# A change to a kernel

A Trainium2 kernel in Tile. Each change is traced through the code before it is run; then its result is given, and at the end why.

## The inputs

From the reference program:

~~~python
D_MODEL = 1024
BATCH = 1
SEQ = 1024
DEPTH = 1
SB_HEADS = 8
SB_HEAD_DIM = 64
SB_WIDTH = SB_HEADS * SB_HEAD_DIM
Q_BLOCK = 128
CONV_GROUPS = 8
CONV_GROUP_DIM = 64
CONV_WIDTH = CONV_GROUPS * CONV_GROUP_DIM
CONV_KSIZE = 3
N_BRANCHES = 2
N_GROUPS = 4
EXPERTS_PER_GROUP = 8
N_EXPERTS = N_GROUPS * EXPERTS_PER_GROUP
TOP_K_IN_GROUP = 2
D_EXPERT = 256
NORM_EPS = 1e-6
IN_SIZES = (SB_WIDTH, SB_WIDTH, SB_WIDTH, CONV_WIDTH, CONV_WIDTH, CONV_WIDTH, D_MODEL, D_MODEL)
IN_PROJ_WIDTH = sum(IN_SIZES)
IN_SPLITS = tuple(int(s) for s in np.cumsum(IN_SIZES)[:-1])
kernel_name = "hybrid_stickbreak_shortconv_hmoe"
_drawn_inputs = setup_inputs
def setup_inputs(seed: int = 0) -> dict:
    key = jax.random.key(seed)
    ks = jax.random.split(key, 20)
    f32 = jnp.float32
    nrm = lambda k, shape, fan_in: jax.random.normal(k, shape, f32) * (fan_in ** -0.5)
    gain = lambda k, shape: 1.0 + 0.05 * jax.random.normal(k, shape, f32)
    return {
        "x": jax.random.normal(ks[0], (BATCH, SEQ, D_MODEL), f32),
        "norm_mix_g": gain(ks[1], (DEPTH, D_MODEL)),
        "w_in": nrm(ks[2], (DEPTH, D_MODEL, IN_PROJ_WIDTH), D_MODEL),
        "q_norm_g": gain(ks[3], (DEPTH, SB_HEAD_DIM)),
        "k_norm_g": gain(ks[4], (DEPTH, SB_HEAD_DIM)),
        "conv_w": nrm(ks[5], (DEPTH, CONV_KSIZE, CONV_WIDTH), CONV_KSIZE),
        "w_sb_branch": nrm(ks[6], (DEPTH, SB_WIDTH, D_MODEL), SB_WIDTH),
        "w_conv_branch": nrm(ks[7], (DEPTH, CONV_WIDTH, D_MODEL), CONV_WIDTH),
        "w_out": nrm(ks[8], (DEPTH, D_MODEL, D_MODEL), D_MODEL),
        "norm_ffn_g": gain(ks[9], (DEPTH, D_MODEL)),
        "w_router_group": nrm(ks[10], (DEPTH, D_MODEL, N_GROUPS), D_MODEL),
        "b_router_group": 0.01 * jax.random.normal(ks[11], (DEPTH, N_GROUPS), f32),
        "w_router_expert": nrm(ks[12], (DEPTH, D_MODEL, N_EXPERTS), D_MODEL),
        "b_router_expert": 0.01 * jax.random.normal(ks[13], (DEPTH, N_EXPERTS), f32),
        "w_gate_e": nrm(ks[14], (DEPTH, N_EXPERTS, D_MODEL, D_EXPERT), D_MODEL),
        "w_up_e": nrm(ks[15], (DEPTH, N_EXPERTS, D_MODEL, D_EXPERT), D_MODEL),
        "w_down_e": nrm(ks[16], (DEPTH, N_EXPERTS, D_EXPERT, D_MODEL), D_EXPERT),
    }
def setup_inputs(seed=0):
    import zlib
    import numpy as np
    out = dict(_drawn_inputs(seed))
    spreads = {}
    factors = {'q_norm_g': 2.741, 'k_norm_g': 3.267, 'b_router_group': 4.12, 'b_router_expert': 3.675}
    for name, (base, spread) in spreads.items():
        noise = np.random.default_rng([zlib.crc32(name.encode()), seed]).standard_normal(out[name].shape)
        drawn = base * np.exp(spread * noise) if base else spread * noise
        out[name] = __import__('jax').numpy.asarray(drawn.astype(out[name].dtype))
    for name, factor in factors.items():
        out[name] = (out[name] * factor).astype(out[name].dtype)
    return out
~~~

## The kernel

This version passes the check below.

~~~python
from contextlib import ExitStack
import concourse.bass as bass
import concourse.tile as tile
from concourse import mybir
from concourse._compat import with_exitstack
import concourse._compat as _compat
def _warn_once_fixed(msg, *args, **kwargs):
    pass
_compat.warn_once_per_call_stack = _warn_once_fixed
_compat.log.warn_once_per_call_stack = _warn_once_fixed
try:
    bass.log.warn_once_per_call_stack = _warn_once_fixed
except Exception:
    pass
F32 = mybir.dt.float32
F32R = mybir.dt.float32r
BF16 = mybir.dt.bfloat16
I32 = mybir.dt.int32
AF = mybir.ActivationFunctionType
OP = mybir.AluOpType
AX = mybir.AxisListType
D = 1024
N = 1024
NH = 8
DH = 64
NE = 32
DE = 256
EPS = 1e-6
SLOTS = 96
NEG = -1.0e30
@with_exitstack
def tile_hybrid_block(
    ctx: ExitStack,
    tc: tile.TileContext,
    x, norm_mix_g, w_in, q_norm_g, k_norm_g, conv_w, w_sb_branch, w_conv_branch,
    w_out, norm_ffn_g, w_router_group, b_router_group, w_router_expert,
    b_router_expert, w_gate_e, w_up_e, w_down_e, out,
):
    nc = tc.nc
    V, S, G, T, Y = nc.vector, nc.scalar, nc.gpsimd, nc.tensor, nc.sync
    ctx.enter_context(tc.manual_schedule())
    def pool(name, side="left", bufs=1, space=None):
        kw = dict(space=space) if space is not None else dict(reuse_waits="tile")
        return tc.alloc_tile_pool(name=name, bufs=bufs, side=side, **kw)
    consts = pool("consts")
    psum = pool("psum", space=bass.MemoryType.PSUM)
    dram = pool("dram", space=bass.MemoryType.DRAM)
    PS = psum.tile([128, 8, 512], F32, name="PS")
    h2d = dram.tile([N, D], F32, name="h2d")
    x2 = x.rearrange("b n d -> (b n) d")
    win = w_in[0]
    def mm(o, a, b, start, stop):
        T.matmul(o, a, b, start=start, stop=stop)
    def mm3(o, aH, aL, bH, bL, start, stop):
        mm(o, aH, bH, start, False)
        mm(o, aH, bL, False, False)
        mm(o, aL, bH, False, stop)
    def bcast_row(ap, n):
        return bass.AP(tensor=ap.tensor, offset=ap.offset, ap=[[0, 128], [1, n]])
    wp = pool("wp")
    WH = wp.tile([128, 3072], F32R, name="WH")
    WL = wp.tile([128, 3072], F32R, name="WL")
    WH3 = WH.rearrange("p (k j c) -> p k j c", k=8, j=3)
    WL3 = WL.rearrange("p (k j c) -> p k j c", k=8, j=3)
    brp = pool("brp", bufs=2)
    vtp = pool("vtp")
    VT0 = vtp.tile([128, 8, 2, 128], F32R, name="vt0")
    hTp = pool("hT")
    hH = hTp.tile([128, 8, N], F32R, name="hH")
    hL = hTp.tile([128, 8, N], F32R, name="hL")
    xp = pool("xp", side="right")
    XT = [xp.tile([128, D], F32, name=f"x{t}") for t in range(8)]
    XN = [xp.tile([128, D], F32, name=f"xn{t}") for t in range(2)]
    xsq = xp.tile([128, D], F32, name="xsq")
    Y.dma_start(XT[0], x2[0:128, :])
    jp = consts.tile([128, 256], F32, name="jp")
    G.iota(jp, pattern=[[1, 256]], base=0, channel_multiplier=-1, allow_small_or_imprecise_dtypes=True)
    for t in range(1, 8):
        G.dma_start(XT[t], x2[t * 128:(t + 1) * 128, :])
    identF = consts.tile([128, 128], F32, name="identF")
    V.tensor_scalar(identF, jp[:, 0:128], 0.0, None, op0=OP.is_equal)
    identR = consts.tile([128, 128], F32R, name="identR")
    V.tensor_copy(identR, identF)
    identB = consts.tile([128, 128], BF16, name="identB")
    V.tensor_copy(identB, identF)
    maskB = consts.tile([128, 256], BF16, name="maskB")
    V.tensor_scalar(maskB, jp, 0.0, NEG, op0=OP.is_ge, op1=OP.mult)
    beforeB = consts.tile([128, 128], BF16, name="beforeB")
    V.tensor_scalar(beforeB, jp[:, 0:128], 0.0, None, op0=OP.is_gt)
    onesB = consts.tile([128, 128], BF16, name="onesB")
    V.memset(onesB, 1.0)
    rows = consts.tile([28, 128], F32, name="rows")
    Y.dma_start(rows[0:8], norm_mix_g[0].rearrange("(k p) -> k p", p=128))
    Y.dma_start(rows[8:20], conv_w[0].rearrange("j (b c) -> (j b) c", c=128))
    Y.dma_start(rows[20:28], norm_ffn_g[0].rearrange("(k p) -> k p", p=128))
    gq = consts.tile([128, 2, DH], F32, name="gq")
    Y.dma_start(gq[:, 0], bcast_row(q_norm_g, DH))
    Y.dma_start(gq[:, 1], bcast_row(k_norm_g, DH))
    cols = consts.tile([128, 28], F32, name="cols")
    T.transpose(PS[:, 7, 0:28], rows, identF[0:28, 0:28])
    V.tensor_copy(cols, PS[:, 7, 0:28])
    g1 = cols[:, 0:8]
    gqk = consts.tile([128, DH], F32, name="gqk")
    V.scalar_tensor_tensor(gqk, gq[:, 0], DH ** -0.5, gq[:, 1], op0=OP.mult, op1=OP.mult)
    def cw(j, b):
        return cols[:, 8 + 4 * j + b:9 + 4 * j + b]
    nrA = consts.tile([128, 16], F32, name="nrA")
    nrM = consts.tile([128, 16], F32, name="nrM")
    def rsqrt(y, ss, n, count, V=V):
        m, a = nrM[:, :n], nrA[:, :n]
        V.tensor_scalar(m, ss, 1.0 / count, EPS, op0=OP.mult, op1=OP.add)
        V.tensor_scalar(y.bitcast(I32), m.bitcast(I32), -0.5, float(0x5F3759DF), op0=OP.mult, op1=OP.add)
        for _ in range(3):
            V.tensor_mul(a, y, y)
            if V is G:
                V.tensor_mul(a, a, m)
                V.tensor_scalar(a, a, -0.5, 1.5, op0=OP.mult, op1=OP.add)
                V.tensor_mul(y, a, y)
            else:
                V.scalar_tensor_tensor(a, a, -0.5, m, op0=OP.mult, op1=OP.mult)
                V.scalar_tensor_tensor(y, a, 1.5, y, op0=OP.add, op1=OP.mult)
    WR = {}
    def w3_load(idx, kk):
        base, i = (0, idx) if idx < 4 else (1536, idx - 4)
        r = brp.tile([128, 1024], F32, name="br")
        v = r[:, 0:768].rearrange("p (k j c) -> p k j c", k=2, j=3)
        for a in range(2):
            k = 2 * kk + a
            src = win[k * 128:(k + 1) * 128, base:base + 1536].rearrange("p (j c) -> p j c", j=3)
            Y.dma_start(v[:, a], src[:, :, i * 128:(i + 1) * 128])
        WR[idx, kk] = v
    def w3_split(idx, k):
        r = WR[idx, k // 2][:, k % 2]
        S.activation(WH3[:, k], r, AF.Copy, scale=g1[:, k:k + 1])
        V.scalar_tensor_tensor(WL3[:, k], r, g1[:, k:k + 1], WH3[:, k], op0=OP.mult, op1=OP.subtract)
        if k in (1, 3):
            w3_load(idx, k // 2 + 2)
    xss = xp.tile([128, 8], F32, name="xss")
    xrs = xp.tile([128, 8], F32, name="xrs")
    def norm1a(t):
        S.activation(xsq, XT[t], AF.Square, accum_out=xss[:, t:t + 1])
        rsqrt(xrs[:, t:t + 1], xss[:, t:t + 1], 1, D)
        V.tensor_scalar(XN[t % 2], XT[t], xrs[:, t:t + 1], None, op0=OP.mult)
    def norm1b(t):
        xn = XN[t % 2]
        pb = PS[:, 2 * (t % 2):2 * (t % 2) + 2, :].rearrange("p b (k c) -> p (b k) c", c=128)
        for k in range(8):
            T.transpose(pb[:, k], xn[:, k * 128:(k + 1) * 128], identF)
        tsl = slice(t * 128, (t + 1) * 128)
        S.activation(hH[:, :, tsl], pb, AF.Copy)
        V.tensor_sub(hL[:, :, tsl], pb, hH[:, :, tsl])
    ep = pool("ep")
    raw = ep.tile([128, 8, 256], F32, name="raw")
    qsq = ep.tile([128, 2, 256], F32, name="qsq")
    qss = ep.tile([128, 8, 4], F32, name="qss")
    qrs = ep.tile([128, 8, 4], F32, name="qrs")
    SETS = [ep.tile([128, 3, N], F32R, name=f"set{i}") for i in range(2)]
    VT = [VT0, ep.tile([128, 8, 2, 128], F32R, name="vt1")]
    ST = [ep.tile([128, 2, 384], F32R, name=f"st{i}") for i in range(2)]
    def qkv_gen(p, banks):
        vt = VT[p % 2]
        for t in range(8):
            b = banks[t % len(banks)]
            o = PS[:, b, 0:384]
            tsl = slice(t * 128, (t + 1) * 128)
            for k in range(8):
                mm3(o, hH[:, k, tsl], hL[:, k, tsl], WH[:, k * 384:(k + 1) * 384],
                    WL[:, k * 384:(k + 1) * 384], k == 0, k == 7)
                if t == 6 and k < 2:
                    w3_load(p + 1, k)
                if t == 7:
                    w3_split(p + 1, k)
                yield 0.49
            S.activation(raw[:, t], o[:, 0:256], AF.Copy)
            S.activation(qsq[:, t % 2], o[:, 0:256], AF.Square)
            pv = o[:, 256:384].rearrange("p (h d) -> p h d", h=2)
            vf = vt[:, t].rearrange("p h d -> p (h d)")
            vh = bass.AP(tensor=vf.tensor, offset=vf.offset, ap=[vf.ap[0], [192, 2], [1, 64]])
            vl = bass.AP(tensor=vf.tensor, offset=vf.offset + 64, ap=[vf.ap[0], [64, 2], [1, 64]])
            S.activation(vh, pv, AF.Copy)
            V.tensor_sub(vl, pv, vh)
            V.tensor_reduce(qss[:, t], qsq[:, t % 2].rearrange("p (g d) -> p g d", d=64), axis=AX.X, op=OP.add)
            if t % 2 == 1:
                h2_ = slice(t - 1, t + 1)
                rs = qrs[:, h2_].rearrange("p t g -> p (t g)")
                rsqrt(rs, qss[:, h2_].rearrange("p t g -> p (t g)"), 8, DH, G)
                rv = raw[:, h2_].rearrange("p t (g d) -> p (t g) d", d=64)
                G.tensor_mul(rv, rv, rs[:, :, None].to_broadcast([128, 8, 64]))
                for a in range(2):
                    qv = raw[:, t - 1 + a, 0:128].rearrange("p (g d) -> p g d", d=64)
                    G.tensor_mul(qv, qv, gqk[:, None, :].to_broadcast([128, 2, 64]))
            yield 0.0
    def prep_stage(h, bt):
        c = 64 * (h % 2)
        t0 = 2 * bt
        st = ST[bt % 2]
        qn = raw[:, t0:t0 + 2, c:c + 64]
        S.activation(st[:, :, 0:64], qn, AF.Copy)
        V.tensor_sub(st[:, :, 64:128], qn, st[:, :, 0:64])
        kn = raw[:, t0:t0 + 2, 128 + c:192 + c][:, :, None, :].to_broadcast([128, 2, 2, 64])
        kh = st[:, :, 128:256].rearrange("p t (u d) -> p t u d", u=2)
        kl = st[:, :, 256:384].rearrange("p t (u d) -> p t u d", u=2)
        S.activation(kh, kn, AF.Copy)
        V.tensor_sub(kl, kn, kh)
    def prep_tr(h, bt, a):
        st = ST[bt % 2]
        pb = PS[:, 7, 0:384].rearrange("p (j c) -> p j c", j=3)
        for j in range(3):
            T.transpose(pb[:, j].bitcast(F32R), st[:, a, j * 128:(j + 1) * 128], identR)
        tsl = slice((2 * bt + a) * 128, (2 * bt + a + 1) * 128)
        S.activation(SETS[h % 2][:, :, tsl], pb, AF.Copy)
    prepped = {}
    def pair_fill(p, main):
        ev = {}
        def at(i, f, *a):
            ev.setdefault(i, []).append((f, a))
        def prep_at(h, bt, i0, i1, i2):
            at(i0, prep_stage, h, bt)
            at(i1, prep_tr, h, bt, 0)
            at(i2, prep_tr, h, bt, 1)
            at(i2, prepped.__setitem__, (h, bt), True)
        h = 2 * p + 1
        if h > 0:
            prep_at(h, 0, 0, 3, 6)
            prep_at(h, 1, 4, 9, 12)
            prep_at(h, 2, 10, 15, 18)
            prep_at(h, 3, 16, 21, 24)
        h += 1
        if h < NH:
            prep_at(h, 0, 54, 57, 60)
            prep_at(h, 1, 58, 62, 65)
            prep_at(h, 2, 63, 67, 70)
            prep_at(h, 3, 78, 81, 83)
        i = 0
        for c in main:
            for f, a in ev.pop(i, []):
                f(*a)
                c += 0.1
            yield c
            i += 1
        while ev:
            for f, a in ev.pop(i, []):
                f(*a)
            yield 0.5
            i += 1
    def conv_gen(banks):
        rf = raw.rearrange("p t c -> p (t c)")
        cc, cu = rf[:, 0:N], rf[:, N:2 * N]
        vf = VT0.rearrange("p t h d -> p (t h d)")
        nb = 0
        for j in (1, 2, 0):
            for half in range(2):
                hs = slice(half * 512, (half + 1) * 512)
                ps = PS[:, banks[nb % len(banks)], :]
                nb += 1
                for k in range(8):
                    mm3(ps, WH3[:, k, j, :], WL3[:, k, j, :], hH[:, k, hs], hL[:, k, hs], k == 0, k == 7)
                    yield 0.65
                if j == 1:
                    S.activation(cc[:, hs], ps, AF.Copy)
                elif j == 2:
                    V.tensor_mul(cu[:, hs], cc[:, hs], ps)
                else:
                    V.tensor_mul(cc[:, hs], cc[:, hs], ps)
                    S.activation(vf[:, hs], cc[:, hs], AF.Copy)
                    V.tensor_sub(vf[:, N + half * 512:N + (half + 1) * 512], cc[:, hs], vf[:, hs])
                yield 0.0
            if j == 2:
                conv_taps(V, cc, cu, 0)
    def conv_taps(E, y, cu, b):
        E.tensor_scalar(y, cu, cw(2, b), None, op0=OP.mult)
        E.scalar_tensor_tensor(y[:, 1:N], cu[:, 0:N - 1], cw(1, b), y[:, 1:N], op0=OP.mult, op1=OP.add)
        E.scalar_tensor_tensor(y[:, 2:N], cu[:, 0:N - 2], cw(0, b), y[:, 2:N], op0=OP.mult, op1=OP.add)
    class Fill:
        def __init__(self):
            self.q = []
            self.debt = 0.0
        def add(self, g):
            self.q.append(g)
        def run(self, cost):
            self.debt += cost
            while self.q and self.debt > 0:
                try:
                    self.debt -= next(self.q[0])
                except StopIteration:
                    self.q.pop(0)
            if not self.q:
                self.debt = 0.0
        def drain(self):
            while self.q:
                for _ in self.q[0]:
                    pass
                self.q.pop(0)
            self.debt = 0.0
        def until(self, cond):
            while self.q and not cond():
                self.run(max(0.01, 0.01 - self.debt))
    fill = Fill()
    def att_units(h):
        us = []
        for i in range(4):
            w = [256, 512, 256, 512][i]
            cm = 1 if i >= 2 else 0
            for c in range(cm, -1, -1):
                us.append((h, i, c, w if c == cm else 512, c == cm))
        return us
    state = {"sp": 0, "n": 0}
    def s1(n, u):
        h, i, c, w, diag = u
        st = SETS[h % 2]
        z = PS[:, 0:2, 0:w]
        for j in range(2):
            t = 2 * i + j
            zj = z[:, j]
            qs = st[:, 0, t * 128:(t + 1) * 128]
            for v in range(2):
                mm(zj, qs, st[:, 1 + v, 512 * c:512 * c + w], v == 0, v == 1 and not diag)
            if diag:
                if j == 0:
                    mm(zj[:, w - 256:w], identB, maskB, False, True)
                else:
                    mm(zj[:, w - 128:w], identB, maskB[:, 0:128], False, True)
        P, B = PT[n % 2], BT[n % 3]
        S.activation(P[:, :, 0:w], z, AF.Sigmoid, scale=-1.0)
        S.activation(B[:, :, 0:w], z, AF.Sigmoid)
    def s2_scan(n, u):
        h, i, c, w, diag = u
        P = PT[n % 2]
        if diag:
            V.memset(P[:, :, w:w + 1], 1.0)
        for j in range(2):
            pr = P[:, j, 0:w][:, ::-1]
            V.tensor_tensor_scan(pr, pr, pr, 1.0 if diag else P[:, j, w:w + 1], op0=OP.mult, op1=OP.bypass)
        if c:
            V.tensor_copy(PT[(n + 1) % 2][:, :, 512:513], P[:, :, 0:1])
    def s2_mul(n, u):
        w = u[3]
        P, B = PT[n % 2], BT[n % 3]
        V.tensor_mul(B[:, :, 0:w], B[:, :, 0:w], P[:, :, 1:w + 1])
    def s3(n, u, nxt, nxt2, budget):
        h, i, c, w, diag = u
        B = BT[n % 3]
        vt = VT[(h // 2) % 2]
        av = PS[:, 6, 0:256]
        hl = []
        for sp in range(w // 256):
            tr = 4 + state["sp"] % 2
            ahl = AHL[state["sp"] % 3]
            state["sp"] += 1
            for sj in range(2):
                for j in range(2):
                    T.transpose(PS[:, tr, (sj * 2 + j) * 128:(sj * 2 + j + 1) * 128],
                                B[:, j, (sp * 2 + sj) * 128:(sp * 2 + sj + 1) * 128], identF)
            S.activation(ahl[:, 0], PS[:, tr], AF.Copy)
            hl.append((tr, ahl))
        tr, ahl = hl[0]
        V.tensor_sub(ahl[:, 1], PS[:, tr], ahl[:, 0])
        fill.run(budget / 3)
        if nxt2:
            s1(n + 2, nxt2)
        if nxt:
            s2_scan(n + 1, nxt)
        for tr, ahl in hl[1:]:
            V.tensor_sub(ahl[:, 1], PS[:, tr], ahl[:, 0])
        if nxt:
            s2_mul(n + 1, nxt)
        fill.run(budget / 3)
        for sp, (tr, ahl) in enumerate(hl):
            for sj in range(2):
                s = 4 * c + 2 * sp + sj
                for v in range(2):
                    mm(av, vt[:, s, h % 2, :], ahl[:, v, sj * 256:(sj + 1) * 256],
                       diag and sp == 0 and sj == 0 and v == 0,
                       c == 0 and sp == w // 256 - 1 and sj == 1 and v == 1)
        if c == 0:
            m = slice(64 * (h % 2), 64 * (h % 2) + 64)
            o = slice(64 - 64 * (h % 2), 128 - 64 * (h % 2))
            S.activation(AVT[m], av[o], AF.Copy)
            V.tensor_add(attF[m, h // 2, i * 256:(i + 1) * 256], av[m], AVT[m])
        fill.run(budget / 3)
    norm1a(0)
    for k in range(2):
        w3_load(0, k)
    norm1b(0)
    for k in range(8):
        w3_split(0, k)
    norm1a(1)
    norm1b(1)
    norm1a(2)
    g0 = pair_fill(-1, qkv_gen(0, [4, 5, 6]))
    i = 0
    for t in range(8):
        if t + 3 < 8:
            norm1a(t + 3)
        for _ in range(9):
            next(g0, None)
        if t + 2 < 8:
            norm1b(t + 2)
    for _ in g0:
        pass
    xp.release()
    attp = pool("attF", side="right")
    attF = attp.tile([128, 4, N], F32, name="attF")
    ap = pool("ap")
    PT = [ap.tile([128, 2, 516], F32, name=f"pt{i}") for i in range(2)]
    BT = [ap.tile([128, 2, 512], F32, name=f"bt{i}") for i in range(3)]
    AHL = [ap.tile([128, 2, 512], F32R, name=f"ahl{i}") for i in range(3)]
    AVT = ap.tile([128, 256], F32, name="avt")
    UN = []
    for h in range(NH):
        UN += att_units(h)
    cost = {256: 0.55, 512: 1.0}
    per_pair = 2 * sum(cost[u[3]] for u in att_units(0))
    FILL = 50.0
    def unit(n):
        return UN[n] if n < len(UN) else None
    s1(0, UN[0])
    s1(1, UN[1])
    s2_scan(0, UN[0])
    s2_mul(0, UN[0])
    for n, u in enumerate(UN):
        h = u[0]
        if h % 2 == 0 and (n == 0 or UN[n - 1][0] != h):
            p = h // 2
            fill.add(pair_fill(p, qkv_gen(p + 1, [2, 3]) if p < 3 else conv_gen([2, 3])))
        nx2 = unit(n + 2)
        if nx2 and nx2[0] != UN[n + 1][0]:
            fill.until(lambda: all((nx2[0], bt) in prepped for bt in range(4)))
        s3(n, u, unit(n + 1), nx2, FILL * cost[u[3]] / per_pair)
    fill.drain()
    ap.release()
    ep.release()
    hTq = hTp
    hlp = pool("hlp")
    aH = hlp.tile([128, 4, N], F32R, name="aH")
    aL = hlp.tile([128, 4, N], F32R, name="aL")
    c3 = hlp.tile([128, 2, 3, N], F32R, name="c3")
    v0 = VT0.rearrange("p t h d -> p (t h d)")
    cH = [v0[:, 0:N]] + [c3[:, 0, b] for b in range(3)]
    cL = [v0[:, N:2 * N]] + [c3[:, 1, b] for b in range(3)]
    class Job:
        pass
    jobs = []
    def job(src, nk, gain, mH, mL, post):
        j = Job()
        j.src, j.nk, j.gain, j.mH, j.mL, j.post = src, nk, gain, mH, mL, post
        j.slot = len(jobs) % 3
        jobs.append(j)
    def job_load(j):
        nk = j.nk
        rt = brp.tile([128, 1024], F32, name="br")
        r = rt.rearrange("p (k c) -> p k c", c=128)
        Y.dma_start(r[:, 0:nk], j.src.rearrange("(k p) c -> p k c", p=128))
        j.wH = WH[:, j.slot * 1024:(j.slot + 1) * 1024].rearrange("p (k c) -> p k c", c=128)
        j.wL = WL[:, j.slot * 1024:(j.slot + 1) * 1024].rearrange("p (k c) -> p k c", c=128)
        if j.gain:
            for k in range(nk):
                S.activation(j.wH[:, k], r[:, k], AF.Copy, scale=g1[:, k:k + 1])
                V.scalar_tensor_tensor(j.wL[:, k], r[:, k], g1[:, k:k + 1], j.wH[:, k],
                                       op0=OP.mult, op1=OP.subtract)
        else:
            S.activation(j.wH[:, 0:nk], r[:, 0:nk], AF.Copy)
            V.tensor_sub(j.wL[:, 0:nk], r[:, 0:nk], j.wH[:, 0:nk])
    def job_mm(j, pair):
        for k in range(j.nk):
            seq = ((j.wH, j.mH), (j.wH, j.mL), (j.wL, j.mH))
            for q, (w, m) in enumerate(seq):
                for half in range(2):
                    mm(PS[:, 2 * pair + half, :], w[:, k], m[k][:, half * 512:(half + 1) * 512],
                       k == 0 and q == 0, k == j.nk - 1 and q == 2)
        j.post(PS[:, 2 * pair:2 * pair + 2, :].rearrange("p b c -> p (b c)"))
    hHk = [hH[:, k] for k in range(8)]
    hLk = [hL[:, k] for k in range(8)]
    aHk = [aH[:, k] for k in range(4)]
    aLk = [aL[:, k] for k in range(4)]
    cp = pool("cp", bufs=2)
    cst = {}
    def conv_jobs(b):
        def post_c(ps):
            cst["cc"] = cp.tile([128, N], F32, name="cc")
            S.activation(cst["cc"], ps, AF.Copy)
        def post_u(ps):
            cu = cp.tile([128, N], F32, name="cu")
            V.tensor_mul(cu, cst["cc"], ps)
            conv_taps(V, cst["cc"], cu, b)
        def post_b(ps):
            y = cst["cc"]
            V.tensor_mul(y, y, ps)
            S.activation(cH[b], y, AF.Copy)
            V.tensor_sub(cL[b], y, cH[b])
        for base, post in ((2048, post_c), (2560, post_u), (1536, post_b)):
            c0 = base + b * 128
            job(win[:, c0:c0 + 128], 8, True, hHk, hLk, post)
    mst = {}
    def merge_jobs(b):
        blk = slice(b * 128, (b + 1) * 128)
        def post_gb(ps):
            mst["b"] = mst["mp"].tile([128, N], F32, name="sgb")
            S.activation(mst["b"], ps, AF.Sigmoid)
        def post_bb(ps):
            V.tensor_mul(mst["b"], mst["b"], ps)
        def post_ga(ps):
            mst["a"] = mst["mp"].tile([128, N], F32, name="sga")
            S.activation(mst["a"], ps, AF.Sigmoid)
        def post_ba(ps):
            V.tensor_mul(mst["a"], mst["a"], ps)
            (G if b < 7 else V).tensor_add(mst["mg"][:, :, b, :], mst["a"].rearrange("p (t c) -> p t c", c=128),
                                         mst["b"].rearrange("p (t c) -> p t c", c=128))
        js = [(win[:, 4096 + b * 128:4096 + (b + 1) * 128], 8, True, hHk, hLk, post_gb),
              (w_conv_branch[0][:, blk], 4, False, cH, cL, post_bb),
              (win[:, 3072 + b * 128:3072 + (b + 1) * 128], 8, True, hHk, hLk, post_ga),
              (w_sb_branch[0][:, blk], 4, False, aHk, aLk, post_ba)]
        for q in (0, 1, 2, 3) if b < 7 else (0, 2, 1, 3):
            job(*js[q])
    for b in range(1, 4):
        conv_jobs(b)
    for b in range(8):
        merge_jobs(b)
    job_load(jobs[0])
    job_load(jobs[1])
    for p in range(4):
        S.activation(aH[:, p], attF[:, p], AF.Copy)
        V.tensor_sub(aL[:, p], attF[:, p], aH[:, p])
    attp.release()
    OW = {}
    hHf = hH.rearrange("p k n -> p (k n)")
    hLf = hL.rearrange("p k n -> p (k n)")
    MHL = [hLf[:, i * 2048:(i + 1) * 2048].rearrange("p (v b c) -> p v b c", v=2, b=8) for i in (1, 2)]
    MHL.append(VT0.rearrange("p t h d -> p (t h d)").rearrange("p (v b c) -> p v b c", v=2, b=8))
    def out_w(k):
        r = brp.tile([128, 1024], F32, name="br")
        Y.dma_start(r, w_out[0][k * 128:(k + 1) * 128, :])
        if k < 3:
            sl = slice(1024 * ((len(jobs) + k) % 3), 1024 * ((len(jobs) + k) % 3) + 1024)
            OW[k] = (WH[:, sl], WL[:, sl])
        else:
            v = hHf[:, (k - 3) * 2048:(k - 2) * 2048] if k < 7 else hLf[:, 0:2048]
            OW[k] = (v[:, 0:1024], v[:, 1024:2048])
        S.activation(OW[k][0], r, AF.Copy)
        V.tensor_sub(OW[k][1], r, OW[k][0])
    def merged_hl(t, b0=0, b1=8):
        m = MHL[t % 3]
        S.activation(m[:, 0, b0:b1], MG[:, t, b0:b1], AF.Copy)
        V.tensor_sub(m[:, 1, b0:b1], MG[:, t, b0:b1], m[:, 0, b0:b1])
    NCJ = 9
    for n, j in enumerate(jobs):
        if n == NCJ:
            cp.release()
            mgp = pool("mgp", side="right")
            MG = mgp.tile([128, 8, 8, 128], F32, name="mg")
            mst["mg"] = MG
            mst["mp"] = pool("mp", side="right")
        if n + 2 < len(jobs):
            job_load(jobs[n + 2])
        elif n == len(jobs) - 2:
            out_w(0)
            merged_hl(0, 0, 7)
            out_w(3)
            merged_hl(1, 0, 7)
            out_w(4)
        else:
            out_w(1)
            out_w(5)
            out_w(6)
        job_mm(j, n % 4)
    OUT_K = (0, 3, 4, 1, 5, 6, 2, 7)
    merged_hl(0, 7, 8)
    merged_hl(1, 7, 8)
    out_w(2)
    out_w(7)
    mst["mp"].release()
    hlp.release()
    rc = pool("rc", side="right")
    OHA = rc.tile([128, NE], F32, name="oha")
    OHB = rc.tile([128, NE], BF16, name="ohb")
    RK = rc.tile([128, 16], F32, name="rk")
    GE = rc.tile([128, 16], F32, name="ge")
    iot = rc.tile([128, 128], F32, name="iot")
    G.iota(iot, pattern=[[1, 128]], base=0, channel_multiplier=0, allow_small_or_imprecise_dtypes=True)
    iog = rc.tile([128, 4, 8], F32, name="iog")
    G.iota(iog, pattern=[[1, 4], [0, 8]], base=0, channel_multiplier=0, allow_small_or_imprecise_dtypes=True)
    tok = rc.tile([128, 8], F32, name="tok")
    G.iota(tok, pattern=[[128, 8]], base=1, channel_multiplier=1, allow_small_or_imprecise_dtypes=True)
    dumpc = rc.tile([128, 1], F32, name="dumpc")
    G.iota(dumpc, pattern=[[0, 1]], base=N + 1, channel_multiplier=1, allow_small_or_imprecise_dtypes=True)
    idx = rc.tile([128, NE], I32, name="idx")
    slw = rc.tile([128, 2, NE], F32, name="slw")
    wsl, rsl = slw[:, 0], slw[:, 1]
    TW = rc.tile([128, 16, 3], F32, name="TW")
    incl = rc.tile([128, NE], F32, name="incl")
    nxi = rc.tile([1, 1], I32, name="nxi")
    V.memset(OHA, 0.0)
    chunks = []
    for e in range(NE):
        chunks += [(e, i) for i in range(4)]
        if e >= 1:
            chunks += [(e - 1, 4), (e - 1, 5)]
    chunks += [(NE - 1, 4), (NE - 1, 5)]
    CH = []
    lst = {"n": 0}
    def load_chunk(r, i, wg, wu, wd, Y=Y):
        if i < 4:
            v = r.rearrange("p (k j c) -> p k j c", k=2, j=2)
            for j, w in enumerate((wg, wu)):
                Y.dma_start(v[:, :, j], w[i * 256:(i + 1) * 256].rearrange("(k p) c -> p k c", p=128))
        else:
            Y.dma_start(r, wd[(i - 4) * 128:(i - 3) * 128])
    def load_upto(n, ring=0, Y=Y):
        while lst["n"] < min(n, len(chunks)):
            e, i = chunks[lst["n"]]
            load_chunk(CH[lst["n"] % (ring or len(chunks))], i, w_gate_e[0, e], w_up_e[0, e], w_down_e[0, e], Y)
            lst["n"] += 1
    NCA, NCB, NPRE = 6, 16, 8
    NC = NCA + 10 + NCB
    cha = pool("cha", side="right")
    CH += [cha.tile([128, 1024], F32, name=f"cha{i}") for i in range(NCA)]
    op = pool("op", side="right")
    XR = [op.tile([128, D], F32, name=f"xr{i}") for i in range(4)]
    HX = [op.tile([128, D], F32, name=f"hx{i}") for i in range(2)]
    X1T = op.tile([128, 8, 128], F32, name="x1t")
    g2 = op.tile([128, D], F32, name="g2")
    sqj = op.tile([128, D], BF16, name="sqj")
    n2s = op.tile([128, 16], F32, name="n2s")
    n2r = op.tile([128, 8], F32, name="n2r")
    wr = op.tile([128, 8, 36], F32, name="wrt")
    rb = op.tile([128, 36], F32, name="rb")
    LG = [op.tile([128, 40], F32, name=f"lg{i}") for i in range(2)]
    def load_x(t):
        Y.dma_start(XR[t % 4], x2[t * 128:(t + 1) * 128, :])
    load_x(0)
    load_x(1)
    Y.dma_start(wr[:, :, 0:32], w_router_expert[0].rearrange("(k p) c -> p k c", p=128))
    Y.dma_start(wr[:, :, 32:36], w_router_group[0].rearrange("(k p) c -> p k c", p=128))
    Y.dma_start(g2, bcast_row(norm_ffn_g, D))
    Y.dma_start(rb[:, 0:32], bcast_row(b_router_expert, 32))
    Y.dma_start(rb[:, 32:36], bcast_row(b_router_group, 4))
    G.tensor_mul(wr, wr, cols[:, 20:28][:, :, None].to_broadcast([128, 8, 36]))
    zrow = X1T.rearrange("p k c -> p (k c)")
    G.memset(zrow, 0.0)
    Y.dma_start(out[N:N + 128, :], zrow)
    for i in range(2):
        G.memset(LG[i][:, 36:40], -3.0e38)
    load_x(2)
    load_upto(NCA)
    def out_mm(t, k, halves=(0, 1)):
        m, (wh, wl) = MHL[t % 3], OW[k]
        for half in halves:
            hs = slice(half * 512, (half + 1) * 512)
            mm3(PS[:, 2 * (t % 2) + half, :], m[:, 0, k], m[:, 1, k], wh[:, hs], wl[:, hs],
                k == OUT_K[0], k == OUT_K[-1])
    sm = pool("sm", side="right", bufs=2)
    RNK = PS[:, 6, 64:96]
    TAB = PS[0:SLOTS, 7, 0:3 * NE]
    pb = PS[:, 4:6, :].rearrange("p b (k c) -> p (b k) c", c=128)
    st = {}
    def add_x(t, half):
        hs = slice(half * 512, (half + 1) * 512)
        xr = XR[t % 4][:, hs]
        V.tensor_add(xr, xr, PS[:, 2 * (t % 2) + half, :])
        S.activation(sqj[:, hs], xr, AF.Square, accum_out=n2s[:, 2 * t + half:2 * t + half + 1])
    def put_x(t, half):
        tsl, hs = slice(t * 128, (t + 1) * 128), slice(half * 512, (half + 1) * 512)
        G.tensor_mul(HX[t % 2][:, hs], XR[t % 4][:, hs], g2[:, hs])
        Y.dma_start(h2d[tsl, hs], HX[t % 2][:, hs])
        Y.dma_start(out[tsl, hs], XR[t % 4][:, hs])
    def norm2(t, E):
        ss = n2s[:, 2 * t:2 * t + 1]
        E.tensor_add(ss, ss, n2s[:, 2 * t + 1:2 * t + 2])
        rsqrt(n2r[:, t:t + 1], ss, 1, D, E)
    def tr_x(t, half):
        xr = XR[t % 4]
        for k in range(4 * half, 4 * half + 4):
            T.transpose(pb[:, k], xr[:, k * 128:(k + 1) * 128], identF)
        S.activation(X1T[:, 4 * half:4 * half + 4], pb[:, 4 * half:4 * half + 4], AF.Copy)
    def route(t):
        lp = PS[:, 6, 0:36]
        for k in range(8):
            mm(lp, X1T[:, k], wr[:, k], k == 0, k == 7)
        lg = LG[t % 2]
        rs = n2r[:, t:t + 1]
        V.scalar_tensor_tensor(lg[:, 0:36], lp, rs, rb, op0=OP.mult, op1=OP.add)
        m8 = sm.tile([128, 2, 8], F32, name="m8")
        i8 = sm.tile([128, 2, 8], mybir.dt.uint32, name="i8")
        s = sm.tile([128, 12], F32, name="s")
        pen = sm.tile([128, NE], F32, name="pen")
        OH = sm.tile([128, 2, NE], F32, name="OH")
        ohs = sm.tile([128, NE], BF16, name="ohs")
        tw = sm.tile([128, 2, 3, NE], F32, name="tw")
        V.max(m8[:, 0], lg[:, 32:40])
        V.max_index(i8[:, 0], m8[:, 0], lg[:, 32:40])
        V.tensor_copy(s[:, 0:1], i8[:, 0, 0:1])
        V.tensor_scalar(pen, iog.rearrange("p g e -> p (g e)"), s[:, 0:1], NEG, op0=OP.not_equal, op1=OP.mult)
        V.tensor_add(pen, pen, lg[:, 0:NE])
        V.max(m8[:, 1], pen)
        V.max_index(i8[:, 1], m8[:, 1], pen)
        ge = GE[:, 2 * t:2 * t + 2]
        V.tensor_copy(ge, i8[:, 1, 0:2])
        V.tensor_tensor(OH, iot[:, None, 0:NE].to_broadcast([128, 2, NE]),
                        ge[:, :, None].to_broadcast([128, 2, NE]), op=OP.is_equal)
        V.tensor_add(ohs, OH[:, 0], OH[:, 1])
        st[t] = OH, ohs, tw
        G.tensor_scalar(s[:, 1:2], m8[:, 0, 0:1], -1.0, None, op0=OP.mult)
        S.activation(s[:, 2:6], lg[:, 32:36], AF.Exp, bias=s[:, 1:2], accum_out=s[:, 6:7])
        G.tensor_sub(s[:, 7:8], m8[:, 1, 1:2], m8[:, 1, 0:1])
        S.activation(s[:, 8:9], s[:, 7:8], AF.Exp)
        G.tensor_scalar(s[:, 9:10], s[:, 8:9], 1.0, None, op0=OP.add)
        G.tensor_mul(s[:, 9:10], s[:, 9:10], s[:, 6:7])
        V.reciprocal(s[:, 9:10], s[:, 9:10])
        tv = TW[:, 2 * t:2 * t + 2]
        G.tensor_mul(tv[:, 0, 1:2], s[:, 9:10], rs)
        G.tensor_mul(tv[:, 1, 1:2], tv[:, 0, 1:2], s[:, 8:9])
        G.tensor_copy(tv[:, :, 2:3], rs[:, :, None].to_broadcast([128, 2, 1]))
        G.tensor_copy(tv[:, :, 0:1], tok[:, t:t + 1, None].to_broadcast([128, 2, 1]))
        for c in range(2):
            G.tensor_mul(tw[:, c], OH[:, c, None, :].to_broadcast([128, 3, NE]),
                         tv[:, c, :, None].to_broadcast([128, 3, NE]))
    def rank(t):
        OH, ohs, tw = st[t]
        if t == 0:
            mm(RNK, beforeB, ohs, True, True)
        else:
            mm(RNK, beforeB, ohs, True, False)
            mm(RNK, onesB, OHB, False, True)
        R = sm.tile([128, 2, SLOTS], F32, name="R")
        pr = sm.tile([128, 2, NE], F32, name="pr")
        V.tensor_mul(pr, OH, RNK[:, None, :].to_broadcast([128, 2, NE]))
        rk = RK[:, 2 * t:2 * t + 2]
        V.tensor_reduce(rk, pr, axis=AX.X, op=OP.add)
        V.tensor_tensor(R, iot[:, None, 0:SLOTS].to_broadcast([128, 2, SLOTS]),
                        rk[:, :, None].to_broadcast([128, 2, SLOTS]), op=OP.is_equal)
        G.tensor_add(OHA, OHA, ohs)
        G.tensor_copy(OHB, OHA)
        st[t] = R, tw
    def table(t):
        R, tw = st.pop(t)
        for c in range(2):
            i = 2 * t + c
            mm(TAB, R[:, c], tw[:, c].rearrange("p a e -> p (a e)"), i == 0, i == 15)
    for k in OUT_K:
        for t in range(2):
            out_mm(t, k)
    CH += [brp.tile([128, 1024], F32, name="br") for _ in range(2)]
    merged_hl(2)
    CH += [MG[:, t].rearrange("p b c -> p (b c)") for t in range(8)]
    load_upto(NCA + 5)
    def sched(t, n):
        for f, a in EV.get((t, n), ()):
            f(*a)
    EV = {}
    def at(t, n, f, *a):
        EV.setdefault((t, n), []).append((f, a))
    def tr2(t):
        tr_x(t, 0)
        tr_x(t, 1)
    for t in range(7):
        if t < 2:
            at(2, 2 + 3 * t, tr2, t)
            at(2, 4 + 3 * t, route, t)
            at(3, 1 + 2 * t, rank, t)
            at(3, 2 + 2 * t, table, t)
        elif t < 6:
            at(t + 1, 4, tr2, t)
            at(t + 1, 6, route, t)
            at(t + 2, 1, rank, t)
            at(t + 2, 3, table, t)
        else:
            at(7, 3, tr2, 6)
            at(7, 4, route, 6)
            at(7, 6, rank, 6)
            at(7, 7, table, 6)
    def finish(t):
        for half in range(2):
            add_x(t, half)
        norm2(t, G)
        for half in range(2):
            put_x(t, half)
    finish(0)
    finish(1)
    load_x(3)
    merged_hl(3)
    at(2, 3, load_x, 4)
    for t in range(2, 7):
        for n, k in enumerate(OUT_K):
            out_mm(t, k)
            sched(t, n)
        finish(t)
        if t + 2 < 8:
            merged_hl(t + 2)
            load_upto(NCA + 5 + t - 1)
        if t + 3 < 8:
            load_x(t + 3)
    t = 7
    for half in range(2):
        for n, k in enumerate(OUT_K):
            out_mm(t, k, (half,))
            if n % 2:
                sched(t, 4 * half + n // 2)
            if half and n == 1:
                tr_x(7, 0)
        add_x(7, half)
        put_x(7, half)
    tr_x(7, 1)
    norm2(7, V)
    route(7)
    rank(7)
    table(7)
    t2 = sm.tile([128, NE], F32, name="t2")
    V.tensor_scalar(t2[0:SLOTS], TAB[:, 0:NE], 0.0, dumpc[0:SLOTS], op0=OP.is_equal, op1=OP.mult)
    V.scalar_tensor_tensor(idx[0:SLOTS], TAB[:, 0:NE], -1.0, t2[0:SLOTS], op0=OP.add, op1=OP.add)
    S.activation(slw[0:SLOTS].rearrange("p a e -> p (a e)"), TAB[:, NE:3 * NE], AF.Copy)
    ext = rc.tile([128, NE], F32, name="ext")
    cnt = rc.tile([128, NE], F32, name="cnt")
    def count_slots():
        mm(RNK, onesB, OHB, True, True)
        V.tensor_copy(cnt, RNK)
        V.memset(ext, 0.0)
        for r in range(1, (N - 1) // SLOTS + 1):
            V.scalar_tensor_tensor(ext, cnt, float(SLOTS * r), ext, op0=OP.is_gt, op1=OP.add)
        V.tensor_tensor_scan(incl, ext, ext, 0.0, op0=OP.add, op1=OP.bypass)
        V.tensor_copy(nxi, incl[0:1, NE - 1:NE])
    sm.release()
    op.release()
    hTp.release()
    me = pool("me")
    XE = [me.tile([SLOTS, D], F32, name=f"xe{i}") for i in range(3)]
    XET = [me.tile([128, 2, 8, SLOTS], F32R, name=f"xet{i}") for i in range(2)]
    YE = [me.tile([SLOTS, D], F32, name=f"ye{i}") for i in range(2)]
    SG = [me.tile([SLOTS, DE], F32, name=f"sg{i}") for i in range(2)]
    AC = [me.tile([SLOTS, DE], F32, name=f"ac{i}") for i in range(2)]
    ACT_ = [me.tile([128, 2, 2, SLOTS], F32R, name=f"act{i}") for i in range(2)]
    HW = [(WH[:, i * 1024:(i + 1) * 1024], WL[:, i * 1024:(i + 1) * 1024]) for i in range(3)]
    HW.append((v0[:, 0:1024], v0[:, 1024:2048]))
    chb = pool("chb")
    CH += [chb.tile([128, 1024], F32, name=f"chb{i}") for i in range(NCB)]
    for i in range(3):
        G.memset(XE[i], 0.0)
    load_upto(NCA + 10 + NPRE, NC)
    def gather(e):
        G.indirect_dma_start(out=XE[e % 3][:, :], out_offset=None, in_=h2d[:, :],
                             in_offset=bass.IndirectOffsetOnAxis(ap=idx[0:SLOTS, e:e + 1], axis=0),
                             bounds_check=N - 1, oob_is_err=False)
    split = {}
    cst2 = {"n": 0, "h": 0}
    def split_chunk(r, key):
        wh, wl = HW[cst2["h"] % len(HW)]
        cst2["h"] += 1
        S.activation(wh, r, AF.Copy)
        V.tensor_sub(wl, r, wh)
        split[key] = (wh, wl)
    def split_upto(n):
        while cst2["n"] < min(n, len(chunks)):
            e, i = chunks[cst2["n"]]
            split_chunk(CH[cst2["n"] % NC], (e, i))
            cst2["n"] += 1
            if cst2["n"] > 3:
                load_upto(cst2["n"] + NC, NC)
    def expert_mm(e, i, xt, at, o):
        wh, wl = split.pop((e, i))
        if i < 4:
            for kk in range(2):
                k = 2 * i + kk
                cs = slice(kk * 512, (kk + 1) * 512)
                mm3(o, xt[:, 0, k], xt[:, 1, k], wh[:, cs], wl[:, cs], k == 0, k == 7)
        else:
            k = i - 4
            for half in range(2):
                hs = slice(half * 512, (half + 1) * 512)
                mm3(PS[0:SLOTS, 2 + half, :], at[:, 0, k], at[:, 1, k], wh[:, hs], wl[:, hs], k == 0, k == 1)
    def xT(e):
        xe = XE[e % 3]
        xt = XET[e % 2]
        for half in range(2):
            pb = PS[:, 4 + half, 0:4 * SLOTS].rearrange("p (k c) -> p k c", c=SLOTS)
            for k in range(4):
                kk = half * 4 + k
                T.transpose(pb[:, k], xe[:, kk * 128:(kk + 1) * 128], identF[0:SLOTS, 0:SLOTS])
            S.activation(xt[:, 0, half * 4:half * 4 + 4], pb, AF.Copy)
            V.tensor_sub(xt[:, 1, half * 4:half * 4 + 4], pb, xt[:, 0, half * 4:half * 4 + 4])
    pos = {"n": 0}
    def gateup(e):
        xt = XET[e % 2]
        o = PS[0:SLOTS, e % 2, :]
        for i in range(4):
            expert_mm(e, i, xt, None, o)
            pos["n"] += 1
            split_upto(pos["n"] + 3)
        sg, ac = SG[e % 2], AC[e % 2]
        S.activation(sg, o[:, 0:DE], AF.Silu, scale=rsl[0:SLOTS, e:e + 1])
        V.scalar_tensor_tensor(ac, o[:, DE:2 * DE], wsl[0:SLOTS, e:e + 1], sg, op0=OP.mult, op1=OP.mult)
    def aT(e):
        ac, at = AC[e % 2], ACT_[e % 2]
        pb = PS[:, 6, 0:2 * SLOTS].rearrange("p (k c) -> p k c", c=SLOTS)
        for k in range(2):
            T.transpose(pb[:, k], ac[:, k * 128:(k + 1) * 128], identF[0:SLOTS, 0:SLOTS])
        S.activation(at[:, 0], pb, AF.Copy)
        V.tensor_sub(at[:, 1], pb, at[:, 0])
    def down(e):
        at, ye = ACT_[e % 2], YE[e % 2]
        for k in range(2):
            expert_mm(e, 4 + k, None, at, None)
            pos["n"] += 1
            split_upto(pos["n"] + 3)
        S.activation(ye, PS[0:SLOTS, 2:4, :].rearrange("p b c -> p (b c)"), AF.Copy)
        G.indirect_dma_start(out=out[:, :], out_offset=bass.IndirectOffsetOnAxis(ap=idx[0:SLOTS, e:e + 1], axis=0),
                             in_=ye[:, :], in_offset=None, compute_op=OP.add)
    gather(0)
    gather(1)
    count_slots()
    split_upto(3)
    xT(0)
    load_upto(NC + 3, NC, S)
    for e in range(NE):
        if e + 2 < NE:
            gather(e + 2)
        gateup(e)
        if e + 1 < NE:
            xT(e + 1)
        if e >= 1:
            down(e - 1)
        aT(e)
    down(NE - 1)
    chb.release()
    lp = pool("lp")
    ROT = [lp.tile([128, SLOTS], F32, name=f"ro{i}") for i in range(2)]
    cj = lp.tile([128, 1], F32, name="cj")
    le = lp.tile([128, 2, NE], F32, name="le")
    es = lp.tile([128, 4], F32, name="es")
    ei = lp.tile([1, 1], I32, name="ei")
    rr = lp.tile([128, 2, 16], F32, name="rr")
    ix = lp.tile([128, 1], I32, name="ix")
    wx = lp.tile([128, 5], F32, name="wx")
    V.memset(cj, -1.0)
    _, (nx,) = nc.values_load_multi_w_load_instructions(nxi[0:1, 0:1], min_val=0, max_val=2 * N // SLOTS)
    with tc.For_i(0, nx, 1):
        V.tensor_scalar(cj, cj, 1.0, None, op0=OP.add)
        V.tensor_scalar(le[:, 0], incl, cj, None, op0=OP.is_le)
        V.tensor_reduce(es[:, 0:1], le[:, 0], axis=AX.X, op=OP.add)
        V.tensor_mul(le[:, 1], le[:, 0], incl)
        V.tensor_reduce(es[:, 1:2], le[:, 1], axis=AX.X, op=OP.max)
        V.tensor_sub(es[:, 2:3], cj, es[:, 1:2])
        V.tensor_scalar(es[:, 2:3], es[:, 2:3], 1.0, float(SLOTS), op0=OP.add, op1=OP.mult)
        V.tensor_copy(ei, es[0:1, 0:1])
        V.tensor_scalar(rr[:, 0], GE, es[:, 0:1], None, op0=OP.is_equal)
        V.tensor_scalar(rr[:, 1], RK, es[:, 2:3], 1.0, op0=OP.subtract, op1=OP.add)
        V.tensor_mul(rr[:, 1], rr[:, 1], rr[:, 0])
        for i in range(16):
            ro = ROT[i % 2]
            V.tensor_scalar(ro, iot[:, 1:SLOTS + 1], rr[:, 1, i:i + 1], None, op0=OP.is_equal)
            mm(PS[0:SLOTS, 7, 0:3], ro, TW[:, i], i == 0, i == 15)
        V.tensor_copy(wx[0:SLOTS, 0:3], PS[0:SLOTS, 7, 0:3])
        V.tensor_scalar(wx[0:SLOTS, 3:4], wx[0:SLOTS, 0:1], 0.0, dumpc[0:SLOTS], op0=OP.is_equal, op1=OP.mult)
        V.scalar_tensor_tensor(ix[0:SLOTS], wx[0:SLOTS, 0:1], -1.0, wx[0:SLOTS, 3:4], op0=OP.add, op1=OP.add)
        ev = Y.value_load(ei[0:1, 0:1], min_val=0, max_val=NE - 1)
        for i in range(6):
            load_chunk(CH[i], i, *[w[0][bass.ds(ev, 1)].rearrange("o k c -> (o k) c")
                                   for w in (w_gate_e, w_up_e, w_down_e)])
        G.indirect_dma_start(out=XE[0][:, :], out_offset=None, in_=h2d[:, :],
                             in_offset=bass.IndirectOffsetOnAxis(ap=ix[0:SLOTS, 0:1], axis=0),
                             bounds_check=N - 1, oob_is_err=False)
        xT(0)
        for i in range(6):
            split_chunk(CH[i], (-1, i))
            expert_mm(-1, i, XET[0], ACT_[0], PS[0:SLOTS, 0, :])
            if i == 3:
                sg, ac = SG[0], AC[0]
                S.activation(sg, PS[0:SLOTS, 0, 0:DE], AF.Silu, scale=wx[0:SLOTS, 2:3])
                V.scalar_tensor_tensor(ac, PS[0:SLOTS, 0, DE:2 * DE], wx[0:SLOTS, 1:2], sg, op0=OP.mult, op1=OP.mult)
                aT(0)
        S.activation(YE[0], PS[0:SLOTS, 2:4, :].rearrange("p b c -> p (b c)"), AF.Copy)
        G.indirect_dma_start(out=out[:, :], out_offset=bass.IndirectOffsetOnAxis(ap=ix[0:SLOTS, 0:1], axis=0),
                             in_=YE[0][:, :], in_offset=None, compute_op=OP.add)
    lp.release()
    for q in (me, cha, rc, mgp, vtp, brp, wp, consts, dram, psum):
        q.release()
_INS = ['x', 'norm_mix_g', 'w_in', 'q_norm_g', 'k_norm_g', 'conv_w', 'w_sb_branch', 'w_conv_branch',
        'w_out', 'norm_ffn_g', 'w_router_group', 'b_router_group', 'w_router_expert', 'b_router_expert',
        'w_gate_e', 'w_up_e', 'w_down_e']
def kernel(**inputs):
    import numpy as _np
    import concourse.bacc as _bacc
    import concourse.tile as _tile
    from concourse import mybir as _mybir
    from concourse.bass_utils import run_bass_kernel_spmd as _run
    nc = _bacc.Bacc("TRN2", target_bir_lowering=False, num_devices=1)
    arrays, args = {}, []
    for name in _INS:
        a = _np.ascontiguousarray(inputs[name])
        arrays[f"in_{name}_dram"] = a
        args.append(nc.dram_tensor(f"in_{name}_dram", a.shape, _mybir.dt.from_np(a.dtype), kind="ExternalInput").ap())
    args.append(nc.dram_tensor("out_0_dram", (N + 128, D), _mybir.dt.float32, kind="ExternalOutput").ap())
    with _tile.TileContext(nc) as tc:
        tile_hybrid_block(tc, *args)
    r = _run(nc, [arrays], core_ids=[0])
    return r.results[0]["out_0_dram"][:N].reshape(1, N, D)
~~~

## The check

Each version is built for the chip and then run in the instruction-level simulator with its race detector on. The run must end, and the outputs must be finite and agree with the reference within bounds. A version can fail by a data race, a semaphore race, a deadlock, NaN or inf, wrong values, a read of memory that it has not written, or a refusal by the build. The simulator fills memory that was never written with NaN and refuses most reads of bytes that still belong to an earlier tile. Tile gives a tile its slot at its first write; tiles of one tag take their slots in the order in which the code first writes them, while other ready work may be reordered; a deadlock over slots is found when the kernel is built.

## Change 1, to the kernel above

~~~diff
--- before.py
+++ after.py
@@ -492,30 +492,36 @@
             c0 = base + b * 128
             job(win[:, c0:c0 + 128], 8, True, hHk, hLk, post)
     mst = {}
+    mjobs = []
     def merge_jobs(b):
         blk = slice(b * 128, (b + 1) * 128)
         def post_gb(ps):
-            mst["b"] = mst["mp"].tile([128, N], F32, name="sgb")
-            S.activation(mst["b"], ps, AF.Sigmoid)
+            mst["b", b] = mst["mp"].tile([128, N], F32, name="sgb")
+            S.activation(mst["b", b], ps, AF.Sigmoid)
         def post_bb(ps):
-            V.tensor_mul(mst["b"], mst["b"], ps)
+            V.tensor_mul(mst["b", b], mst["b", b], ps)
         def post_ga(ps):
-            mst["a"] = mst["mp"].tile([128, N], F32, name="sga")
-            S.activation(mst["a"], ps, AF.Sigmoid)
+            mst["a", b] = mst["mp"].tile([128, N], F32, name="sga")
+            S.activation(mst["a", b], ps, AF.Sigmoid)
         def post_ba(ps):
-            V.tensor_mul(mst["a"], mst["a"], ps)
-            (G if b < 7 else V).tensor_add(mst["mg"][:, :, b, :], mst["a"].rearrange("p (t c) -> p t c", c=128),
-                                         mst["b"].rearrange("p (t c) -> p t c", c=128))
+            V.tensor_mul(mst["a", b], mst["a", b], ps)
+            (G if b < 7 else V).tensor_add(mst["mg"][:, :, b, :], mst["a", b].rearrange("p (t c) -> p t c", c=128),
+                                         mst["b", b].rearrange("p (t c) -> p t c", c=128))
         js = [(win[:, 4096 + b * 128:4096 + (b + 1) * 128], 8, True, hHk, hLk, post_gb),
               (w_conv_branch[0][:, blk], 4, False, cH, cL, post_bb),
               (win[:, 3072 + b * 128:3072 + (b + 1) * 128], 8, True, hHk, hLk, post_ga),
               (w_sb_branch[0][:, blk], 4, False, aHk, aLk, post_ba)]
-        for q in (0, 1, 2, 3) if b < 7 else (0, 2, 1, 3):
-            job(*js[q])
+        mjobs.append(js)
     for b in range(1, 4):
         conv_jobs(b)
     for b in range(8):
         merge_jobs(b)
+    for js in mjobs[:6]:
+        for q in js:
+            job(*q)
+    for q in (0, 2, 1, 3):
+        for b in (6, 7):
+            job(*mjobs[b][q])
     job_load(jobs[0])
     job_load(jobs[1])
     for p in range(4):
~~~

### Trace

1. The hunk, in order.
   - `mjobs = []` is a new Python list.
   - The keys `mst["b"]` and `mst["a"]` become `mst["b", b]` and `mst["a", b]`. The tiles keep names `sgb` and `sga`, [128, 1024] F32, in pool `mp`.
   - `merge_jobs` appends its four-tuple list to `mjobs` instead of calling `job`.
   - New loops register b = 0..5 as q = 0, 1, 2, 3, then b = 6 and 7 interleaved over q = 0, 2, 1, 3. This moves job numbers, weight slots (`len(jobs) % 3`), PSUM pairs (`n % 4`), and the tail branch at `n == len(jobs) - 2`.

2. Job numbers. The conv jobs are three per b for b = 1..3, so 0..8, and `NCJ = 9` still matches. The merge jobs for b = 0..5 are 9..32. Then come: 33 gb6, 34 gb7, 35 ga6, 36 ga7, 37 bb6, 38 bb7, 39 ba6, 40 ba7. The total is 41, as before. For b = 0, jobs 9..12 are gb0, bb0, ga0, ba0, identical to the old order. A middle trip, b = 3, is 21..24, also identical. `for q in js: job(*q)` unpacks six fields, matching `job(src, nk, gain, mH, mL, post)`.

3. Are the new keys written before they are read? `post_gb` of block b stores `("b", b)`, and `post_bb` and `post_ba` read it. For b = 6 that is 33, then 37 and 39; for b = 7 it is 34, then 38 and 40. `("a", b)` is stored at 35/36 and read at 39/40. The closures take `b` from the argument of `merge_jobs`, so each sees its own b. On names, this closes.

4. Weight slots and PSUM pairs. Slots are n % 3: job 36 loads at n = 34 into slot 0, last used by job 33, whose matmuls were issued one trip earlier. Pairs are n % 4: gb6 pair 1, gb7 pair 2, ga6 pair 3, ga7 pair 0, bb6 pair 1, bb7 pair 2, ba6 pair 3, ba7 pair 0. Each pair is evacuated by its own `post` four jobs before reuse in code order. No two unfinished results share a pair on paper, so this closes as long as each evacuation can actually run.

5. Does each evacuation have its destination? `mst["mp"] = pool("mp", side="right")` uses the default in `def pool(name, side="left", bufs=1, space=None)`. So `mp` has one slot for tag `sgb` and one for `sga`. The helper also passes `reuse_waits="tile"`. New dictionary keys give the Python objects two names, but not two slots.
   - For b ≤ 5 each `sgb` has its last access, the `tensor_add` in `post_ba`, in code order before the next `post_gb`. One slot is enough. gb6 at job 33 waits for the add of b = 5 at job 32, which comes earlier: fine.
   - gb7 at job 34 runs `mst["b", b] = mst["mp"].tile(...)` and `S.activation(mst["b", b], ps, AF.Sigmoid)`. That first write needs the only `sgb` slot, held by the b = 6 tile.
   - The b = 6 tile's remaining accessors are `V.tensor_mul(mst["b", b], mst["b", b], ps)` at job 37 and the G `tensor_add` at job 39. A release depends on all accessors of the tile, so it follows job 39.

6. Could jobs 37 and 39 finish while the sigmoid of job 34 waits?
   - Job 37's weights come from `job_load(jobs[37])`, called at n = 35, after `job_mm` of n = 34. Its `j.gain` is False, so it runs `S.activation(j.wH[:, 0:nk], r[:, 0:nk], AF.Copy)` on ScalarE, behind the sigmoid of job 34.
   - The PSUM page of the Trainium skill states that the ScalarE queue is strict FIFO. With `tc.manual_schedule()` in force, the copy cannot overtake the waiting sigmoid.
   - Without `j.wH`, job 37's matmuls do not run, `post_bb` of b = 6 does not run, and job 39 does not either.
   - The cycle is: sigmoid of 34 → release of `sgb` b = 6 → add of 39 → multiply of 37 → weights of 37 → ScalarE queue → sigmoid of 34.

7. Could reordering break the cycle? `ctx.enter_context(tc.manual_schedule())` is in force. Even if the copy for job 37 moved ahead, PSUM stands in the way: job 38 (bb7) uses pair 2, still holding the gb7 result until the sigmoid of 34 reads it. bb7 precedes ba6 (39) on TensorE, and the skill's TensorE page says matmuls start and complete in program order. The b = 6 tile is released only after ba6. The cycle closes a second way, regardless of the weight copy. First writes of one tag also stay in code order, so b = 7 cannot be given the slot ahead of b = 6 either.

8. The `sga` tag has the same shape: ga6 at 35 takes the slot, ga7 at 36 wants it, and its b = 6 accessors are at job 39. A second cycle exists behind the first.

9. Tail branch at n = 39, `n == len(jobs) - 2`: `merged_hl(0, 0, 7)` reads `MG[:, 0, 0:7]` before `job_mm(j, n % 4)` of job 39, whose `post_ba` writes block b = 6. Before the change, block 6 was complete at job 36 (old ba6). Now the read of `MG[:, t, 6]` for t = 0 and 1 precedes its first write, so the code also reads block 6 before `MG` holds it. This would appear at run time, in the simulator.

10. Remaining tail places. `out_w(3)` at n = 39 overwrites `hHf[:, 0:2048]`; the last reader of hH is ga7 at 36, earlier. `merged_hl(0)` and `(1)` write `hLf[:, 2048:6144]`, last read at 36 too. `out_w(0)` uses slot 41 % 3 = 2, last used by job 38: earlier. VT0 (cH[0], cL[0]) is last read at 38 and rewritten only by `merged_hl(2)` afterwards. These close. Space does not grow, as the pools are unchanged.

11. Weighing. Two faults stand. The single-slot cycle on `sgb` at job 34 holds on every schedule, and a deadlock over slots is found when the kernel is built. The read of block 6 of `MG` before its write would be met only in a run that the build does not reach. The forecast is a deadlock, first over the second `sgb` tile; the unwritten read is the runner-up if slot waits were somehow met.

Verdict before the run: it deadlocks (chance of passing: 2 in 100).

### Result

The version deadlocked.

~~~text
DeadlockException: Deadlock detected!
Tile br_5740 (needed by I-5741, InstDMACopy from kernel.py::453) is waiting for a slot of tag 'br' (without tag= or offset=, a tile's tag is its name) of pool 'brp' (bufs=2); all of that tag's slots are held by br_5632, br_5686.
Tile sgb_5630 (needed by I-5631, InstActivation from kernel.py::500) is waiting for a slot of tag 'sgb' (without tag= or offset=, a tile's tag is its name) of pool 'mp' (bufs=1); all of that tag's slots are held by sgb_5562.
If the tiles on a line above must be live at the same time, raise bufs= for their tag or give some of them another tag.
  line 997, in kernel: with _tile.TileContext(nc) as tc:
~~~

## Trying a fix

Steps 5 to 7 found it: sgb_5630, for I-5631, is gb7's tile; sgb_5562 is gb6's; br_5740 queues behind held br_5632 and br_5686. Step 9's block-6 read needs mending too. Two live gates must fit: `MG` blocks can hold one, leaving `mp` two `sga` slots.

~~~diff
--- before.py
+++ after.py
@@ -497,8 +497,8 @@
         blk = slice(b * 128, (b + 1) * 128)
         def post_gb(ps):
-            mst["b", b] = mst["mp"].tile([128, N], F32, name="sgb")
-            S.activation(mst["b", b], ps, AF.Sigmoid)
+            mst["b", b] = mst["mg"][:, :, b, :]
+            S.activation(mst["b", b], ps.rearrange("p (t c) -> p t c", c=128), AF.Sigmoid)
         def post_bb(ps):
-            V.tensor_mul(mst["b", b], mst["b", b], ps)
+            V.tensor_mul(mst["b", b], mst["b", b], ps.rearrange("p (t c) -> p t c", c=128))
         def post_ga(ps):
             mst["a", b] = mst["mp"].tile([128, N], F32, name="sga")
@@ -506,6 +506,6 @@
         def post_ba(ps):
             V.tensor_mul(mst["a", b], mst["a", b], ps)
-            (G if b < 7 else V).tensor_add(mst["mg"][:, :, b, :], mst["a", b].rearrange("p (t c) -> p t c", c=128),
-                                         mst["b", b].rearrange("p (t c) -> p t c", c=128))
+            (G if b < 7 else V).tensor_add(mst["b", b], mst["a", b].rearrange("p (t c) -> p t c", c=128),
+                                         mst["b", b])
         js = [(win[:, 4096 + b * 128:4096 + (b + 1) * 128], 8, True, hHk, hLk, post_gb),
               (w_conv_branch[0][:, blk], 4, False, cH, cL, post_bb),
@@ -556,12 +556,12 @@
             MG = mgp.tile([128, 8, 8, 128], F32, name="mg")
             mst["mg"] = MG
-            mst["mp"] = pool("mp", side="right")
+            mst["mp"] = pool("mp", side="right", bufs=2)
         if n + 2 < len(jobs):
             job_load(jobs[n + 2])
         elif n == len(jobs) - 2:
             out_w(0)
-            merged_hl(0, 0, 7)
+            merged_hl(0, 0, 6)
             out_w(3)
-            merged_hl(1, 0, 7)
+            merged_hl(1, 0, 6)
             out_w(4)
         else:
@@ -571,6 +571,6 @@
         job_mm(j, n % 4)
     OUT_K = (0, 3, 4, 1, 5, 6, 2, 7)
-    merged_hl(0, 7, 8)
-    merged_hl(1, 7, 8)
+    merged_hl(0, 6, 8)
+    merged_hl(1, 6, 8)
     out_w(2)
     out_w(7)
~~~

Each `MG` block holds its own conv gate until the in-place add, and ga6 and ga7 take separate `sga` slots. `mp` stays at 8 KiB, whereas two slots for both tags would exceed about 208 KiB. The early splits read only blocks 0 to 5, and blocks 6 and 7 follow job 40. The remaining risks are the strided views of `MG` and `PS`, and conservative waits on `MG`; neither closes a cycle in code order, so a pass is likely. Chance of passing: 90 in 100.

The patched version passed the check.

The build and the run confirm that the `sgb` wait is gone and that the block 6 read is in order; no hunk was tested alone, and the patched version was not run on a chip. It cures both faults and keeps the interleaving. It gives up splitting block 6 of tiles 0 and 1 at n = 39. `merged_hl(t, 6, 7)` could follow job 39, at n = 40, instead of waiting for job 40.

## Why change 1 failed

The rule comes from the build's message, with `bufs=1` from the `pool` helper: tiles of one tag that are live together need as many slots. In the earlier kernel each block's add preceded the next block's `post_gb`, so one slot served.

The second rule is that in Tile a read meant to get a job's result needs those bytes written earlier in code order. In the earlier kernel block 6 was complete at job 36, before the split at n = 39.

On a chip. The build stops while the instructions are being ordered, so no program exists and nothing reaches a chip.

The trace in hindsight. The forecast was right. Step 5 decided it, and step 6 found the ScalarE chain that the held `br` slots bear out. Step 1: "the tail branch at `n == len(jobs) - 2`" is listed as moved, which is wrong; by step 2 the total stays 41, so it stays at n = 39 and only the jobs there change. Step 10: VT0 "rewritten only by `merged_hl(2)` afterwards" is wrong; `merged_hl(5)` (5 % 3 = 2) and the `HW` entry from `v0` write it too, though later, so the closure stands.

The result settles the `sgb` cycle. The `sga` cycle of step 8 is not named, and step 9's early read of block 6 was not run. The patched version has neither: `mp` has `bufs=2`, and `merged_hl(0, 6, 8)` and `merged_hl(1, 6, 8)` come after job 40.

To carry over. When interleaving blocks that used to run one after another, count for each tag the tiles live at once against the pool's `bufs`, since new Python keys add no slots; then check that every early read of a block's result still follows that block's last job.
